# A change to a kernel

A Trainium2 kernel in Tile. Each change is traced through the code before it is run; then its result is given, and at the end why.

## The inputs

From the reference program:

~~~python
D_MODEL = 2048
BATCH = 1
SEQ = 512
DEPTH = 1
DEC_BATCH = 8
DEC_SEQ = 8
PAST_LEN = 1024
PAGE_SIZE = 128
N_RET_HEADS = 8
RET_DK = 128
RET_DV = 128
RET_CHUNK = 128
ROPE_BASE = 10000.0
N_DIFF_HEADS = 8
DIFF_D = 64
DIFF_DV = 2 * DIFF_D
Q_BLOCK = 128
N_BUCKETS = 32
MAX_EXACT = N_BUCKETS // 2
MAX_DISTANCE = 128
N_MEM = 256
N_XHEADS = 4
X_HEAD_DIM = 128
D_FF = -(-8 * D_MODEL // (3 * 256)) * 256
RMS_EPS = 1e-6
RET_W = N_RET_HEADS * RET_DV
DIFF_W = N_DIFF_HEADS * DIFF_DV
MIX_WIDTH = RET_W + DIFF_W
IN_COLS = (N_RET_HEADS * RET_DK, N_RET_HEADS * RET_DK, RET_W, RET_W,
           N_DIFF_HEADS * 2 * DIFF_D, N_DIFF_HEADS * 2 * DIFF_D, DIFF_W)
D_IN = sum(IN_COLS)
IN_SPLITS = tuple(int(v) for v in np.cumsum(IN_COLS)[:-1])
kernel_name = 'hymba_retention_diffattn_decoder_step'
~~~

The reference program's inputs, by name, type and shape:

~~~text
x_prompt: float32 [1, 512, 2048]
x_sample: float32 [8, 8, 2048]
cache_k: float32 [1, 80, 128, 8, 128]
cache_v: float32 [1, 80, 128, 8, 128]
state_ret: float32 [1, 8, 8, 128, 128]
cache_mem_k: float32 [1, 8, 256, 4, 128]
cache_mem_v: float32 [1, 8, 256, 4, 128]
page_table: int32 [8, 8]
mem_prompt: float32 [1, 256, 2048]
rel_bias: float32 [32, 8]
norm_pre_mix: float32 [1, 2048]
norm_post_mix: float32 [1, 2048]
norm_pre_x: float32 [1, 2048]
norm_post_x: float32 [1, 2048]
norm_pre_ffn: float32 [1, 2048]
norm_post_ffn: float32 [1, 2048]
norm_mem: float32 [1, 2048]
w_in: float32 [1, 2048, 7168]
w_out: float32 [1, 2048, 2048]
ret_gn: float32 [1, 1024]
diff_gn: float32 [1, 1024]
lam_q1: float32 [1, 64]
lam_k1: float32 [1, 64]
lam_q2: float32 [1, 64]
lam_k2: float32 [1, 64]
w_xq: float32 [1, 2048, 512]
w_xk: float32 [1, 2048, 512]
w_xv: float32 [1, 2048, 512]
w_xo: float32 [1, 512, 2048]
w_gate: float32 [1, 2048, 5632]
w_up: float32 [1, 2048, 5632]
w_down: float32 [1, 5632, 2048]
~~~

## The kernel

This version passes the check below. Parts that the changes do not touch are left out, as marked.

~~~python
import math
from contextlib import ExitStack
from types import SimpleNamespace
import numpy as np
import concourse.bacc as bacc
import concourse.bass as bass
import concourse.tile as tile
from concourse import mybir
from concourse._compat import with_exitstack
from concourse.bass_utils import run_bass_kernel_spmd
from concourse.masks import make_identity
F32 = mybir.dt.float32
F32R = mybir.dt.float32r
I32 = mybir.dt.int32
U32 = mybir.dt.uint32
AF = mybir.ActivationFunctionType
ALU = mybir.AluOpType
AX = mybir.AxisListType
PSUM = bass.MemoryType.PSUM
DRAM = bass.MemoryType.DRAM
P = 128
D = 2048
KT = D // P
TP, NB, TS = 512, 8, 8
NS = NB * TS
T = TP + NS
HN = T // 2
PAST = 1024
NPG = PAST // P
NPHYS = 80
NMEM = 256
XH = 4
DFF = 5632
FT = DFF // P
NFC = 5
EPS = 1e-6
LAM_INIT = 0.8 - 0.6 * math.exp(-0.3 * 0)
NEG = -1e30
BW = 640
GPM, GQM, GPX, GQX, GPF, GQF, GMEM, GRET, GDIF = 0, 16, 32, 48, 64, 80, 96, 112, 120
@with_exitstack
def step_kernel(ctx: ExitStack, tc: tile.TileContext, a: dict, o: dict):
    nc = tc.nc
    V, S, G, TE, SY = nc.vector, nc.scalar, nc.gpsimd, nc.tensor, nc.sync
    def act(out, in_, func, **kw):
        S.activation(out, in_, func, **kw)
    cp = ctx.enter_context(tc.tile_pool(name="cp", bufs=1))
    wp = ctx.enter_context(tc.tile_pool(name="wp", bufs=2))
    tg = ctx.enter_context(tc.tile_pool(name="tg", bufs=5))
    ap_ = ctx.enter_context(tc.tile_pool(name="acts", bufs=1))
    dp = ctx.enter_context(tc.tile_pool(name="dp", bufs=1, space=DRAM))
    ident = cp.tile([P, P], F32, name="ident")
    make_identity(nc, ident)
    ones = cp.tile([P, P], F32, name="ones")
    G.memset(ones, 1.0)
    epst = cp.tile([P, 1], F32, name="epst")
    G.memset(epst, EPS)
    gains = cp.tile([P, 128], F32, name="gains")
    SY.dma_start(gains, a["gains"])
    mixd = dp.tile([KT, P, T], F32, name="mixd")
    x1d = dp.tile([KT, P, T], F32, name="x1d")
    x2d = dp.tile([KT, P, T], F32, name="x2d")
    fd = dp.tile([FT, P, T], F32, name="fd")
    def bank(name):
        return pa.tile([P, 512], F32, tag="a", name=name)
    def t576(name):
        return tg.tile([P, T], F32, tag="t576", name=name)
    def halves(t):
        return t.rearrange("p (h n) -> p h n", h=2)
    def wraw(src, name, n=1024):
        raw = wp.tile([P, 1024], F32, tag="wraw", name=f"wr_{name}", bufs=3)
        SY.dma_start(raw[:, :n], src.rearrange("p a b -> p (a b)") if len(src.shape) == 3 else src)
        return raw[:, :n]
    def wsplit(raw, name, n=1024):
        hi = wp.tile([P, 1024], F32R, tag="whi", name=f"wh_{name}")[:, :n]
        act(hi, raw, AF.Copy)
        lo = wp.tile([P, 1024], F32R, tag="wlo", name=f"wl_{name}")[:, :n]
        V.tensor_tensor(lo, raw, hi.bitcast(F32), ALU.subtract)
        r = "p (k c) -> p k c"
        return hi.rearrange(r, c=P), lo.rearrange(r, c=P)
    def wload(src, name, n=1024):
        return wsplit(wraw(src, name, n), name, n)
    def split(hi, lo, src, gain=None):
        if gain is None:
            act(hi, src, AF.Copy)
            V.tensor_tensor(lo, src, hi.bitcast(F32), ALU.subtract)
        else:
            act(hi, src, AF.Copy, scale=gain)
            V.scalar_tensor_tensor(lo, src, gain, hi.bitcast(F32), ALU.mult, ALU.subtract)
    def xhalves(hi, lo):
        return (hi[:, :HN], lo[:, :HN]), (hi[:, HN:], lo[:, HN:])
    def mm3(outs, w, x, start, stop):
        whi, wlo = w
        for i, (ws, xi) in enumerate(((whi, 0), (whi, 1), (wlo, 0))):
            for po, h in outs:
                TE.matmul(po, ws, x[h][xi], start=start and i == 0, stop=stop and i == 2)
    def dpair(name):
        t = pd.tile([P, 2, 512], F32, tag="d", name=name)
        outs = [(t[:, 0, :HN], 0), (t[:, 1, :HN], 1)]
        return outs, [(t[:, :, :HN], halves)]
    def apair(name, bk=None):
        t0, t1 = (bk or bank)(name + "a"), (bk or bank)(name + "b")
        outs = [(t0[:, :HN], 0), (t1[:, :HN], 1)]
        return outs, [(t0[:, :HN], lambda t: t[:, :HN]), (t1[:, :HN], lambda t: t[:, HN:T])]
    def gemm_block(src, xs, evac, name, order=None):
        nk = len(xs)
        order = list(range(nk)) if order is None else order
        outs, parts = dpair(name)
        ws = None
        for i in range(nk):
            if i % 8 == 0:
                ws = wload(src[order[i] // 8], f"{name}_{i}")
            k = order[i]
            mm3(outs, (ws[0][:, k % 8, :], ws[1][:, k % 8, :]), xs[k], i == 0, i == nk - 1)
        evac(parts)
    def gemm_group(src, xs, evacs, name, order, prep, prs=None, pre=None, raw=None):
        nb = len(evacs)
        if prs is None:
# ... lines 119 to 134 left out
        for j in range(nb):
            evacs[j](prs[j][1] if raw is None else None)
    def raw_evac(dst, parts, eng=0):
        for i, (ps, vw) in enumerate(parts):
            if i % 2 < eng:
                V.tensor_copy(vw(dst), ps)
            else:
                act(vw(dst), ps, AF.Copy)
    def bcast_rstd(accs, out, n, width, tag, bk=None, dve=True):
        accs = accs if isinstance(accs, list) else [accs]
        bk = bk or bank
        cw = next(c for c in (128, 96, 64) if width % c == 0)
        nch = width // cw
        pr = bk(f"{tag}_pr")
        for i in range(nch):
            for j, acc in enumerate(accs):
                TE.matmul(
                    pr[:cw, i : i + 1],
                    acc[:, i * cw : (i + 1) * cw],
                    ones[:, 0:1],
                    start=j == 0,
                    stop=j == len(accs) - 1,
                )
        r = cp.tile([P, 8], F32, tag="rsm", name=f"{tag}_r", bufs=2)
        act(r[:cw, :nch], pr[:cw, :nch], AF.Sqrt, scale=1.0 / n, bias=epst[:cw])
        V.reciprocal(r[:cw, :nch], r[:cw, :nch])
        if dve:
            V.tensor_tensor(
                out[:cw].rearrange("p (c j) -> p c j", j=cw),
                ident[:cw, :cw].unsqueeze(1).to_broadcast([cw, nch, cw]),
                r[:cw, :nch].unsqueeze(2).to_broadcast([cw, nch, cw]),
                ALU.mult,
            )
        else:
            for i in range(nch):
                act(out[:cw, i * cw : (i + 1) * cw], ident[:cw, :cw], AF.Copy, scale=r[:cw, i : i + 1])
        nh = (width + 511) // 512
        w = width // nh
        pbs = [bk(f"{tag}_ps{i}") for i in range(nh)]
        for i in range(nh):
            TE.matmul(pbs[i][:, :w], ones[:cw], out[:cw, i * w : (i + 1) * w], start=True, stop=True)
        for i in range(nh):
            o_ = out[:, i * w : (i + 1) * w]
            if i == nh - 1 and dve:
                V.tensor_copy(o_, pbs[i][:, :w])
            else:
                act(o_, pbs[i][:, :w], AF.Copy)
    SL = [f"ac{i}" for i in range(32)] + [f"sx{i}" for i in range(24)]
    spool = {}
    def slot(i, name, dtype=F32):
        pool = ap_ if i < 32 else spool["s2"]
        return pool.tile([P, T], dtype, tag=SL[i], name=name)
    acts = [None] * KT
    def new_act(k, nm):
        hi, lo = slot(k, f"{nm}h{k}", F32R), slot(16 + k, f"{nm}l{k}", F32R)
        acts[k] = xhalves(hi, lo)
        return hi, lo
    NAT = list(range(KT))
    def opslot(op, st):
        return op * 8 + st
    O11, O2H, O2L, OAH, OAL, OBH, OBL = range(7)
    O21, OT2, OT1, OT3, OT4, O22 = range(1, 7)
    SO = [k for st in range(8) for k in (st, st + 8)]
    def hl(t):
        return t[:, :HN], t[:, HN:]
    def strassen_env(fp, fbank):
# ... lines 201 to 204 left out
        def w2(name):
            return fp.tile([P, 1024], F32, tag="wraw2", name=name, bufs=3)
        def mkpair(oh, ol, st, src, e0, e1):
            hi = slot(opslot(oh, st), f"oph{oh}_{st}", F32R)
            lo = slot(opslot(ol, st), f"opl{ol}_{st}", F32R)
            split(hi, lo, src)
            p = xhalves(hi, lo)
            ops[e0][st], ops[e1][st] = p
            return p
        def put_x(k, y, gain):
# ... lines 215 to 218 left out
            if k < 8:
# ... lines 220 to 222 left out
                p1 = hl(fp.tile([P, T], F32R, tag="b12", name=f"b12_{st}", bufs=2))
# ... lines 224 to 227 left out
        def build_t(st):
            b11, b12 = xgs[st][:, :HN], xgs[st][:, HN:]
            b21, b22 = xgs[st + 8][:, :HN], xgs[st + 8][:, HN:]
            ta = fp.tile([P, T], F32, tag="tt", name=f"ta{st}", bufs=2)
            tb = fp.tile([P, T], F32, tag="tt", name=f"tb{st}", bufs=2)
            V.tensor_tensor(ta[:, :HN], b12, b11, ALU.subtract)
            V.tensor_tensor(ta[:, HN:], b22, ta[:, :HN], ALU.subtract)
            V.tensor_tensor(tb[:, :HN], b22, b12, ALU.subtract)
            V.tensor_tensor(tb[:, HN:], b21, ta[:, HN:], ALU.subtract)
            mkpair(OAH, OAL, st, ta, OT1, OT2)
            mkpair(OBH, OBL, st, tb, OT3, OT4)
        def wsplit3(raw, name):
            i = wturn[0] % 3
            wturn[0] += 1
            if i < 2:
                return wsplit(raw, name)
            hi = fp.tile([P, 1024], F32R, tag="whi3", name=f"wh_{name}")
            act(hi, raw, AF.Copy)
            lo = fp.tile([P, 1024], F32R, tag="wlo3", name=f"wl_{name}")
            V.tensor_tensor(lo, raw, hi.bitcast(F32), ALU.subtract)
            r = "p (k c) -> p k c"
            return hi.rearrange(r, c=P), lo.rearrange(r, c=P)
        def strassen(b0, b1, nm):
            def raw2(name, src=None):
                t = w2(f"w2_{name}")
                if src is not None:
                    SY.dma_start(t, src.rearrange("p a b -> p (a b)"))
                return t
            X, Y, Z = fbank(f"X{nm}"), fbank(f"Y{nm}"), fbank(f"Z{nm}")
            def prod(bk, w, op, first):
                for st in range(8):
                    for i, (wx, xi) in enumerate(((0, 0), (0, 1), (1, 0))):
                        TE.matmul(
                            bk[:, :HN],
                            w[wx][:, st, :],
                            ops[op][st][xi],
                            start=first and st == 0 and i == 0,
                            stop=st == 7 and i == 2,
                            skip_group_check=True,
                        )
            def ctmp(name):
                return fp.tile([P, HN], F32, tag="ctmp", name=f"{name}{nm}", bufs=4)
# ... lines 270 to 299 left out
    with ExitStack() as pha:
        cA = pha.enter_context(tc.tile_pool(name="cA", bufs=1))
        rstd = cA.tile([P, T], F32, name="rstd")
        qd = dp.tile([8, P, T], F32, name="qd")
        gd = dp.tile([8, P, T], F32, name="gd")
        rawd = dp.tile([4, P, T], F32, name="rawd")
        kdec = cA.tile([P, 16], F32, name="kdec")
        bdm = cA.tile([NS, NB], F32, name="bdm")
        ph1 = pha.enter_context(ExitStack())
        spool["s2"] = ph1.enter_context(tc.tile_pool(name="s2a", bufs=1))
        fa = ph1.enter_context(tc.tile_pool(name="fa", bufs=1))
        pf1 = ph1.enter_context(tc.tile_pool(name="pf1", bufs=8, space=PSUM))
        def fb1(name):
            return pf1.tile([P, 512], F32, tag="f", name=name)
        e1 = strassen_env(fa, fb1)
        acc = fa.tile([P, T], F32, name="acc0")
        def prep_x(k):
            xk = t576(f"x{k}")
            SY.dma_start(xk, a["xT"][k])
            e1.put_x(k, xk, gains[:, GPM + k : GPM + k + 1])
            if k == 0:
                act(acc, xk, AF.Square)
            else:
                act(xk, xk, AF.Square)
                G.tensor_tensor(acc, acc, xk, ALU.add)
# ... lines 325 to 337 left out
        for st in range(8):
            e1.build_t(st)
        lamv = cA.tile([64, 4], F32, name="lamv")
        SY.dma_start(lamv, a["lam"])
        lamp = cA.tile([64, 2], F32, name="lamp")
# ... lines 343 to 345 left out
        lame = cA.tile([P, 2], F32, name="lame")
        act(lame, lps[:, :2], AF.Exp)
        ncoef = cA.tile([P, 2], F32, name="ncoef")
# ... lines 349 to 351 left out
        dgn = cA.tile([P, 8], F32, name="dgn")
# ... lines 353 to 357 left out
        io = cA.tile([P, 1], I32, name="io")
        G.iota(io, pattern=[[0, 1]], base=0, channel_multiplier=2)
        iof = cA.tile([P, 2], F32, name="iof")
# ... lines 361 to 363 left out
        for g in range(2):
            ix = cA.tile([P, NB * NPG], U32, name=f"idx{g}")
            V.tensor_scalar(ix, ptf, 256.0, iof[:, g : g + 1], ALU.mult, ALU.add)
            idx.append(ix)
        rb33 = cA.tile([33, 8], F32, name="rb33")
# ... lines 369 to 372 left out
        biasd = [dp.tile([P, BW], F32, name=f"biasd{h}") for h in range(8)]
        br8d = dp.tile([8, BW], F32, name="br8d")
        def prep_bias():
            row = e1.w2("brow")[:8, :BW]
            p0, p1 = fb1("bp0"), fb1("bp1")
            TE.matmul(p0[:8], rb33, ohp[:, :512], start=True, stop=True)
            TE.matmul(p1[:8, : BW - 512], rb33, ohp[:, 512:], start=True, stop=True)
            act(row[:, :512], p0[:8], AF.Copy)
            act(row[:, 512:], p1[:8, : BW - 512], AF.Copy)
            SY.dma_start(br8d, row)
            for h in range(8):
                SY.dma_start(biasd[h], br8d[h : h + 1, :].to_broadcast([P, BW]))
        rb4 = cA.tile([P, 8], F32, name="rb4")
        SY.dma_start(rb4, a["rel_bias4"])
        msel = cA.tile([P, 2, 32], F32, name="msel")
        SY.dma_start(msel, a["msel"])
        newm = cA.tile([P, 16], F32, name="newm")
# ... lines 390 to 392 left out
        selc = cA.tile([P, 64], F32, name="selc")
# ... lines 394 to 396 left out
        def gate_out(h, t):
            V.tensor_tensor(t, t, rstd, ALU.mult)
            act(t, t, AF.Silu)
            S.dma_start(gd[h], t)
        def fin_in(b, t):
            h = b % 8
            if b >= 48 or 40 <= b < 48:
                V.tensor_tensor(t, t, rstd, ALU.mult)
                S.dma_start(o["vT" if b >= 48 else "kT"][h], t)
            elif b >= 32:
                V.scalar_tensor_tensor(t, t, 0.125, rstd, ALU.mult, ALU.mult)
                S.dma_start(qd[h], t)
            elif b >= 24:
                gate_out(h, t)
            else:
                S.dma_start(rawd[3], t)
        units = [(32 + h, 40 + h) for h in range(8)] + [(48 + 2 * i, 49 + 2 * i) for i in range(4)]
        units += [(25, 26), (27, 28), (29, 30), (31, 1)]
        for n, (b0, b1) in enumerate(units):
            steps = e1.strassen(a["w_in"][b0], a["w_in"][b1], f"in{n}")
            next(steps)
            if n == 0:
                bcast_rstd(acc, rstd, D, T, "rs0", fb1, dve=False)
                gate_out(0, inr[3])
            ts = next(steps)
            if n == 1:
                prep_bias()
# ... lines 424 to 426 left out
        pctx = ctx.enter_context(ExitStack())
        pd = pctx.enter_context(tc.tile_pool(name="pd", bufs=2, space=PSUM))
        pa = pctx.enter_context(tc.tile_pool(name="pa", bufs=3, space=PSUM))
        pu_ = pctx.enter_context(tc.tile_pool(name="pu", bufs=1, space=PSUM))
        tA = pha.enter_context(tc.tile_pool(name="tA", bufs=2))
        def t512(name):
            return tA.tile([P, 512], F32, tag="t512", name=name, bufs=8)
        def small(name, w=2):
            return tA.tile([P, 8], F32, tag="small", name=name, bufs=8)[:, :w]
        def kvt(name, w=1024):
            return tA.tile([P, 1024], F32, tag="kv", name=name, bufs=4)[:, :w]
        for st in range(8):
            t = t576(f"xh{st}")
            SY.dma_start(t[:, :HN], a["xT"][st][:, HN:])
            p1 = hl(slot(opslot(OAH, st), f"xh{st}", F32R))
# ... lines 442 to 448 left out
        msb = [None, None]
        def evac_mul(dst, parts, src):
            for ps, vw in parts:
                V.tensor_tensor(vw(dst), ps, vw(src), ALU.mult)
        def prep_samples(g):
            qbd[g] = tA.tile([P, NB * 128 + 16], F32, tag="qbd", name=f"qbd{g}", bufs=1)
            G.memset(qbd[g], 0.0)
            kts[g] = tA.tile([P, 4, NS], F32, tag="kts", name=f"kts{g}", bufs=1)
            vts[g] = tA.tile([NS, 4, P], F32, tag="vts", name=f"vts{g}", bufs=1)
            msb[g] = tA.tile([P, 4, NS], F32, tag="msb", name=f"msb{g}", bufs=1)
            qv = qbd[g][:, 16:].rearrange("p (b h c) -> p b h c", b=NB, h=4)
            pvs = sbank(f"vns{g}")
            for hh in range(4):
                h = 4 * g + hh
                qs = tA.tile([P, 2, NS], F32, tag="qs", name=f"qs{h}", bufs=2)
# ... lines 464 to 471 left out
        def load_bias(h):
            tb = t512(f"tb{h}")
            d = biasd[h]
            SY.dma_start(tb, bass.AP(tensor=d.tensor, offset=d.offset + 127, ap=[[BW - 1, P], [1, 512]]))
            return tb
        def prep_sample_bias(g):
            near = tA.tile([P, 512], F32, tag="near", name=f"near{g}", bufs=1)
            wt = tA.tile([P, 128], F32, tag="wt", name=f"wt{g}", bufs=1)
            G.memset(wt, NEG)
            p0, p1 = bank(f"sb0_{g}"), bank(f"sb1_{g}")
            for i in range(2):
                ohs = kvt(f"ohs{g}_{i}", 520)
                SY.dma_start(ohs, a["oh_s"][i])
                lt = tA.tile([P, 4, 32], F32, tag="lt", name=f"lt{g}_{i}", bufs=1)
# ... lines 486 to 501 left out
            return near, wt
        def norm_rows(on, src, ss):
            act(ss, ss, AF.Sqrt, scale=1.0 / P, bias=epst)
            V.reciprocal(ss, ss)
            V.tensor_tensor(
                on.rearrange("p (c v) -> p c v", c=4),
                src.rearrange("p (c v) -> p c v", c=4),
                ss.unsqueeze(2).to_broadcast([P, 4, P]),
                ALU.mult,
            )
        def to_cols(on, nm):
            pt = bank(f"nt_{nm}")
            for i in range(4):
                TE.transpose(pt[:, i * P : (i + 1) * P], on[:, i * P : (i + 1) * P], ident)
            return pt
        def norm_store(on, ss, dst, gcol, nm):
            norm_rows(on, on, ss)
            pt = to_cols(on, nm)
            om = t512(f"om_{nm}")
            act(om, pt, AF.Copy, scale=gcol)
            S.dma_start(dst, om)
        def diff_prompt(h):
            q, k, v = (tA.tile([P, TP], F32, tag=f"p{c}", name=f"p{c}{h}", bufs=1) for c in "qkv")
# ... lines 525 to 529 left out
            pv = bank(f"vn{h}")
            for i in range(4):
                TE.transpose(pv[:, i * P : (i + 1) * P], v[:, i * P : (i + 1) * P], ident)
            vn = t512(f"vn{h}")
            V.tensor_copy(vn, pv)
            on = t512(f"on{h}")
            ss = small(f"ss{h}", 4)
            for qb in range(4):
                nk = P * (qb + 1)
                mx, nmx, sm, cf = (small(f"{n}{h}_{qb}") for n in ("mx", "nm", "sm", "cf"))
                pr = []
                for m in range(2):
                    ps = bank(f"s{h}_{qb}_{m}")
                    rows = slice(64 * m, 64 * m + 64)
                    TE.matmul(ps[:, :nk], q[rows, qb * P : (qb + 1) * P], k[rows, :nk], start=True, stop=True)
                    st = t512(f"p{h}_{qb}_{m}")
                    V.tensor_tensor_reduce(
                        st[:, :nk], ps[:, :nk], tb[:, 512 - nk :], 1.0, -3e38, ALU.add, ALU.max, mx[:, m : m + 1]
# ... lines 548 to 560 left out
                pt = bank(f"at{h}_{qb}")
                for i in range(qb + 1):
                    TE.transpose(pt[:, i * P : (i + 1) * P], pr[0][:, i * P : (i + 1) * P], ident)
                at = t512(f"at{h}_{qb}")
                act(at[:, :nk], pt[:, :nk], AF.Copy)
                po = bank(f"po{h}_{qb}")
                for i in range(qb + 1):
                    TE.matmul(
                        po[:, :P], at[:, i * P : (i + 1) * P], vn[:, i * P : (i + 1) * P], start=i == 0, stop=i == qb
                    )
                V.tensor_copy(on[:, qb * P : (qb + 1) * P], po[:, :P])
                sq = tA.tile([P, P], F32, tag="ssq", name=f"sq{h}_{qb}", bufs=1)
                act(sq, po[:, :P], AF.Square, accum_out=ss[:, qb : qb + 1])
            norm_store(on, ss, mixd[8 + h][:, :TP], dgn[:, h : h + 1], f"d{h}")
        def kv_load(src, b, g, c, name):
            t = kvt(name).rearrange("p (j n) -> p j n", j=2)
            for j in range(2):
                pg = b * NPG + 2 * c + j
                G.indirect_dma_start(
                    t[:, j, :], None, src, bass.IndirectOffsetOnAxis(ap=idx[g][:, pg : pg + 1], axis=0)
                )
            return t
        def sbank(name):
            return pu_.tile([P, 512], F32, tag="u", name=name)
        def ssmall(name, w=2):
            return tA.tile([P, 8], F32, tag="smallu", name=name, bufs=8)[:, :w]
        def sample_pair(b0, g):
            nm = f"u{g}_{b0}"
            near, wt = sbias[g]
            pr = tA.tile([P, PAST + NS], F32, tag="sp", name=f"p{nm}", bufs=1)
            mx = ssmall(f"mx{nm}", 3)
            def qcols(bb, hh):
                c0 = ((b0 + bb) * 4 + hh) * 32 + 16 * (1 - bb)
                return qbd[g][:, c0 : c0 + 32]
# ... lines 595 to 633 left out
            nmx, sm, cs = ssmall(f"nm{nm}", 1), ssmall(f"sm{nm}", 1), tA.tile([P, 64], F32, tag="cs", name=f"cs{nm}")
# ... lines 635 to 643 left out
            at = tA.tile([P, 9 * 64 + 24], F32, tag="sat", name=f"at{nm}", bufs=1)
# ... lines 645 to 671 left out
            sq = tA.tile([P, P], F32, tag="ssq2", name=f"sq{nm}", bufs=1)
# ... lines 673 to 677 left out
            ob = tA.tile([P, 2, P], F32, tag="ob", name=f"ob{nm}", bufs=1)
# ... lines 679 to 697 left out
        def prep_ret():
            rt = tA.tile([P, 2 * T], F32, name="rot", bufs=1)
            rot[0], rot[1] = rt[:, :T], rt[:, T:]
            SY.dma_start(rot[0], a["rotc"])
            SY.dma_start(rot[1], a["rots"])
            V.tensor_tensor(rot[0], rot[0], rstd, ALU.mult)
            V.tensor_tensor(rot[1], rot[1], rstd, ALU.mult)
        def ev_rot(dst, nm):
            def f(parts):
                t1 = t576(f"rt_{nm}")
                for ps, vw in parts:
                    V.tensor_tensor(vw(dst), ps, vw(rot[0]), ALU.mult)
                    V.tensor_tensor(vw(t1)[0:64], ps[64:128], vw(rot[1])[64:128], ALU.mult)
                    V.tensor_tensor(vw(t1)[64:128], ps[0:64], vw(rot[1])[0:64], ALU.mult)
                G.tensor_tensor(dst, dst, t1, ALU.add)
            return f
        def ret_dense(h):
            q = tA.tile([P, T], F32, tag="q", name=f"rq{h}")
            k = tA.tile([P, T], F32, tag="k", name=f"rk{h}")
            v = tA.tile([P, T], F32, tag="v", name=f"rv{h}", bufs=1)
            def loaded(i, nm):
                t = t576(nm)
                SY.dma_start(t, rawd[i])
                return [(t, lambda x: x)]
            if h == 0:
                ev_rot(q, "q0")(loaded(0, "lq0"))
                ev_rot(k, "k0")(loaded(1, "lk0"))
                evac_mul(v, loaded(2, "lv0"), rstd)
                return q, k, v
            if h == 1:
                ev_rot(q, "q1")(loaded(3, "lq1"))
            else:
                gemm_block(a["w_in"][h], acts, ev_rot(q, f"q{h}"), f"rq{h}")
            gemm_block(a["w_in"][8 + h], acts, ev_rot(k, f"k{h}"), f"rk{h}", NAT if h > 1 else NAT[8:] + NAT[:8])
            gemm_block(a["w_in"][16 + h], acts, lambda parts: evac_mul(v, parts, rstd), f"rv{h}")
            return q, k, v
        def ret_head(h, q, k, v):
            gam = 1.0 - 2.0 ** (-5.0 - h)
            cd, g8 = gam**128, gam**8
            rc = tA.tile([P, 384], F32, tag="rc", name=f"rc{h}")
            SY.dma_start(rc, a["retc"][h])
            s0 = tA.tile([P, NB, P], F32, tag="s0", name=f"s0_{h}", bufs=1)
            SY.dma_start(s0, a["state"][h])
            pk, pv = bank(f"rkn{h}"), bank(f"rvn{h}")
            for i in range(4):
                TE.transpose(pk[:, i * P : (i + 1) * P], k[:, i * P : (i + 1) * P], ident)
                TE.transpose(pv[:, i * P : (i + 1) * P], v[:, i * P : (i + 1) * P], ident)
            kn, vn = t512(f"rkn{h}"), t512(f"rvn{h}")
            V.tensor_scalar(kn, pk, kdec[:, h : h + 1], None, ALU.mult)
            act(vn, pv, AF.Copy)
            pss = bank(f"rsn{h}")
            TE.transpose(pss[:NS, 0:P], k[:, TP:], ident)
            TE.transpose(pss[:NS, P : 2 * P], v[:, TP:], ident)
            TE.matmul(pss[:NS, 256:320], k[:, TP:], q[:, TP:], start=True, stop=True)
            kns = tA.tile([NS, P], F32, tag="kns", name=f"kns{h}", bufs=1)
            vns = tA.tile([NS, P], F32, tag="vns", name=f"vns{h}", bufs=1)
            V.tensor_scalar(kns, pss[:NS, 0:P], kdec[:NS, 8 + h : 9 + h], None, ALU.mult)
            V.tensor_copy(vns, pss[:NS, P : 2 * P])
            scs = tA.tile([NS, NS], F32, tag="scs", name=f"scs{h}", bufs=1)
            V.tensor_tensor(scs, pss[:NS, 256:320], rc[:NS, 256:320], ALU.mult)
            pc = bank(f"rsc{h}")
            for i in range(4):
                cs = slice(i * P, (i + 1) * P)
                TE.matmul(pc[:, cs], k[:, cs], q[:, cs], start=True, stop=True)
            sc = t512(f"rsc{h}")
            V.tensor_tensor(
                sc.rearrange("p (c j) -> p c j", c=4),
                pc.rearrange("p (c j) -> p c j", c=4),
                rc[:, 0:128].unsqueeze(1).to_broadcast([P, 4, P]),
                ALU.mult,
            )
            qd = t576(f"qd{h}")
            G.tensor_tensor(
                qd[:, :TP].rearrange("p (c j) -> p c j", c=4),
                q[:, :TP].rearrange("p (c j) -> p c j", c=4),
                rc[:, 128:256].unsqueeze(1).to_broadcast([P, 4, P]),
                ALU.mult,
            )
            G.tensor_tensor(qd[:, TP:], q[:, TP:], rc[:, 320:384], ALU.mult)
            pst = bank(f"rst{h}")
            for i in range(4):
                cs = slice(i * P, (i + 1) * P)
                TE.matmul(pst[:, cs], kn[:, cs], vn[:, cs], start=True, stop=True)
            st = t512(f"rst{h}")
            V.tensor_copy(st[:, 0:P], pst[:, 0:P])
            for i in range(1, 4):
                V.scalar_tensor_tensor(
                    st[:, i * P : (i + 1) * P],
                    st[:, (i - 1) * P : i * P],
                    cd,
                    pst[:, i * P : (i + 1) * P],
                    ALU.mult,
                    ALU.add,
                )
            S.dma_start(o["retp"][h], st[:, 3 * P :])
            po = bank(f"ro{h}")
            for i in range(4):
                cs = slice(i * P, (i + 1) * P)
                TE.matmul(po[:, cs], sc[:, cs], vn[:, cs], start=True, stop=i == 0)
                if i > 0:
                    TE.matmul(po[:, cs], qd[:, cs], st[:, (i - 1) * P : i * P], start=False, stop=True)
            ss = small(f"rss{h}", 4)
            on = t512(f"ron{h}")
            for i in range(4):
                sq = tA.tile([P, P], F32, tag="ssq", name=f"rsq{h}_{i}", bufs=1)
                act(sq, po[:, i * P : (i + 1) * P], AF.Square, accum_out=ss[:, i : i + 1])
            norm_rows(on, po, ss)
            gcol = gains[:, GRET + h : GRET + h + 1]
            pt = to_cols(on, f"r{h}")
            om = tA.tile([P, T], F32, tag="om", name=f"rom{h}", bufs=1)
            act(om[:, :TP], pt, AF.Copy, scale=gcol)
            pos = bank(f"ros{h}")
            TE.matmul(pos[:, :NS], vns, scs, start=True, stop=False)
            for b in range(NB):
                TE.matmul(
                    pos[:, 8 * b : 8 * b + 8],
                    s0[:, b, :],
                    qd[:, TP + 8 * b : TP + 8 * b + 8],
# ... lines 816 to 818 left out
            sq = tA.tile([P, P], F32, tag="ssq", name=f"rsqs{h}", bufs=1)
            act(sq[:, :NS], pos[:, :NS], AF.Square)
            rs = tA.tile([P, NS], F32, tag="rs64", name=f"rs64_{h}", bufs=1)
            bcast_rstd(sq[:, :NS], rs, P, NS, f"hr{h}")
            V.scalar_tensor_tensor(om[:, TP:], pos[:, :NS], gcol, rs, ALU.mult, ALU.mult)
            vbd = tA.tile([NS, NB, P], F32, tag="vbd", name=f"vbd{h}", bufs=1)
            V.tensor_tensor(
# ... lines 826 to 830 left out
            for i in range(2):
                pu = bank(f"ru{h}_{i}")
                TE.matmul(pu, kns, vbd[:, 4 * i : 4 * i + 4, :], start=True, stop=True)
                s0v = s0[:, 4 * i : 4 * i + 4, :].rearrange("p b v -> p (b v)")
                V.scalar_tensor_tensor(s0v, s0v, g8, pu, ALU.mult, ALU.add)
            S.dma_start(o["rets"][h], s0)
            return om
        def ret_gate(h, om):
            gt = t576(f"rg{h}")
            SY.dma_start(gt, gd[h])
            V.tensor_tensor(gt, gt, om, ALU.mult)
            if h == 7:
                hi, lo = new_act(7, "mx")
                split(hi, lo, gt)
            else:
                S.dma_start(mixd[h], gt)
# ... lines 847 to 849 left out
        for h in range(8):
# ... lines 851 to 855 left out
            sample_pair(2 * (h % 4), h // 4)
            om = ret_head(h, *r)
            ret_gate(h, om)
    bctx = ctx.enter_context(ExitStack())
    m0 = ctx.enter_context(ExitStack())
    m0p = m0.enter_context(tc.tile_pool(name="m0", bufs=1))
    yctx = ExitStack()
    yp = yctx.enter_context(tc.tile_pool(name="yp", bufs=1))
    korder = list(range(8, 16)) + list(range(8))
    def prep_mix(k):
        if k == 7:
            return
        m = t576(f"mx{k}")
        SY.dma_start(m, mixd[k])
        hi, lo = new_act(k, "mx")
        split(hi, lo, m)
    def post_evac(dst, acc, g0):
        def mk(j):
            def f(parts):
                y = dst(j)
                sq = acc if j == 0 else t576(f"psq{g0}_{j}")
                for ps, vw in parts:
                    act(vw(sq), ps, AF.Square)
                for ps, vw in parts:
                    act(vw(y), ps, AF.Copy, scale=gains[:, g0 + j : g0 + j + 1])
                if j > 0:
                    (V if j == KT - 1 else G).tensor_tensor(acc, acc, sq, ALU.add)
            return f
        return mk
    acc1 = yp.tile([P, T], F32, name="acc1")
    acc2 = m0p.tile([P, T], F32, name="acc2")
    rsb = yp.tile([P, T], F32, name="rsb")
    xr = [yp.tile([P, T], F32, tag=f"xr{k}", name=f"xr{k}") for k in range(KT)]
    mk = post_evac(lambda j: xr[j], acc1, GQM)
    gemm_group(a["w_out_g"], acts, [mk(j) for j in range(2)], "wo0", korder, prep_mix)
    mp = yctx.enter_context(tc.tile_pool(name="mp", bufs=1))
    macc = mp.tile([P, NMEM], F32, name="macc")
    mrs = mp.tile([P, NMEM], F32, name="mrs")
    mact = []
    def prep_mem():
        for k in range(KT):
            mt = t576(f"mt{k}")
            SY.dma_start(mt[:, :NMEM], a["memT"][k])
            mhl = mp.tile([P, 2, NMEM], F32R, name=f"mhl{k}")
            split(mhl[:, 0, :], mhl[:, 1, :], mt[:, :NMEM], gains[:, GMEM + k : GMEM + k + 1])
            mact.append(((mhl[:, 0, :], mhl[:, 1, :]),))
            if k == 0:
                act(macc, mt[:, :NMEM], AF.Square)
            else:
                act(mt[:, NMEM : 2 * NMEM], mt[:, :NMEM], AF.Square)
                G.tensor_tensor(macc, macc, mt[:, NMEM : 2 * NMEM], ALU.add)
    mkT, mvn = [], []
    def mem_block(j):
        po = pd.tile([P, 2, 512], F32, tag="d", name=f"mem{j}")[:, 0, :NMEM]
# ... lines 910 to 914 left out
        t = m0p.tile([P, NMEM], F32, tag=f"mk{j}" if j < 4 else "mvt", name=f"mkv{j}")
# ... lines 916 to 919 left out
        else:
# ... lines 921 to 923 left out
            vn = m0p.tile([P, NMEM], F32, name=f"mvn{j}")
# ... lines 925 to 933 left out
    bcast_rstd(acc1, rsb, D, T, "rsb1")
    def add_dram(y, src, direct):
        if direct:
            t = t576("xk")
            SY.dma_start(t, src)
            V.tensor_tensor(y, y, t, ALU.add)
        else:
            G.dma_start(y, src, accum_op=ALU.add)
# ... lines 942 to 954 left out
    rsx = m0p.tile([P, T], F32, name="rsx")
    xqs = m0p.tile([P, XH, NS + 24], F32, name="xqs")
    G.memset(xqs[:, :, NS:], 0.0)
    xq = [None] * XH
    u0 = pu_.tile([P, 512], F32, tag="u", name="xq_u")
# ... lines 960 to 969 left out
    def ev_xq_raw(h):
        def f(_):
            V.tensor_tensor(xq[h], xq[h], rsx, ALU.mult)
            V.tensor_copy(xqs[:, h, :NS], xq[h][:, TP:])
        return f
# ... lines 975 to 987 left out
    def cl(name):
        i = cti[0]
        cti[0] += 1
        if i < KT:
            return yp.tile([P, T], F32, tag=f"xr{i}", name=name)[:, :512]
        return slot(ctl[i % len(ctl)], name)[:, :512]
    def ct(name):
        i = ctl[(cti[1] + 16) % len(ctl)]
        cti[1] += 1
        return slot(i, name)[:, :512]
# ... lines 998 to 1003 left out
    xos = m0p.tile([P, XH, NS], F32, name="xos")
    SC = 128.0**-0.5
    def small2(name, w):
        return m0p.tile([P, 8], F32, tag="sm2", name=name, bufs=8)[:, :w]
    def softmax_rows(ps, pr, n, nm):
        nmx, sm = small2(f"m{nm}", n), small2(f"z{nm}", n)
        V.tensor_reduce(nmx, ps, AX.X, ALU.max, negate=True)
        V.tensor_scalar(nmx, nmx, SC, None, ALU.mult)
        for j in range(n):
            act(pr[j], ps[:, j, :], AF.Exp, scale=SC, bias=nmx[:, j : j + 1], accum_out=sm[:, j : j + 1])
        V.reciprocal(sm, sm)
        return sm
    def cross_sample(b0):
        nm = f"s{b0}"
# ... lines 1018 to 1030 left out
        ps = pu_.tile([P, 512], F32, tag="u", name=f"xss{b0}")
# ... lines 1032 to 1045 left out
        pt = bank(f"yt{b0}")
# ... lines 1047 to 1050 left out
        po = bank(f"yo{b0}")
# ... lines 1052 to 1071 left out
    def cross_prompt(h):
        ps = pd.tile([P, 2, 512], F32, tag="d", name=f"xs{h}")
        for qb in range(4):
# ... lines 1075 to 1084 left out
        pt = [bank(f"xt{h}_{k}") for k in range(2)]
# ... lines 1086 to 1099 left out
        po = bank(f"xo{h}")
# ... lines 1101 to 1115 left out
    dsq = m0p.tile([P, 1], F32, name="dsq")
# ... lines 1117 to 1121 left out
    spool["s2"] = ctx.enter_context(tc.tile_pool(name="s2", bufs=1))
    fp = ctx.enter_context(tc.tile_pool(name="fp", bufs=1))
    acc3 = fp.tile([P, T], F32, name="acc3")
    acc4 = fp.tile([P, T], F32, name="acc4")
    rsf = fp.tile([P, T], F32, name="rsf")
    def w2(name):
        return fp.tile([P, 1024], F32, tag="wraw2", name=name, bufs=3)
    yslot = {}
    free = [opslot(op, 7) for op in range(7)] + [opslot(op, 6) for op in range(7)]
    for st in range(6, -1, -1):
# ... lines 1132 to 1134 left out
    def ydst(j):
        yx[j] = slot(yslot[j], f"yx{j}") if j in yslot else w2(f"yx{j}")[:, :T]
        return yx[j]
    mk = post_evac(ydst, acc3, GQX)
    for j in range(KT):
        outs, parts = dpair(f"xo_{j}")
# ... lines 1141 to 1147 left out
    pf = ctx.enter_context(tc.tile_pool(name="pf", bufs=8, space=PSUM))
    def fbank(name):
        return pf.tile([P, 512], F32, tag="f", name=name)
    bcast_rstd(acc3, rsf, D, T, "rsb2", fbank)
    e2 = strassen_env(fp, fbank)
    def prep_b2(k):
        ym = yx[k]
        y = t576(f"ym2_{k}")
        V.tensor_tensor(y, ym, rsf, ALU.mult)
        add_dram(y, x1d[k], k in (0, 8))
        e2.put_x(k, y, gains[:, GPF + k : GPF + k + 1])
        S.dma_start(x2d[k], y)
        if k == 0:
            act(acc4, y, AF.Square)
        else:
            act(ym, y, AF.Square)
            G.tensor_tensor(acc4, acc4, ym, ALU.add)
# ... lines 1165 to 1167 left out
    def ev_gate(i):
        def f(_):
            V.tensor_tensor(gut[2 * i], gut[2 * i], rsf, ALU.mult)
            act(gut[2 * i], gut[2 * i], AF.Silu)
        return f
    def ev_up(i):
        def f(_):
            u = gut[2 * i + 1]
            V.tensor_tensor(u, u, rsf, ALU.mult)
            V.tensor_tensor(u, u, gut[2 * i], ALU.mult)
            S.dma_start(fd[i], u)
        return f
# ... lines 1180 to 1189 left out
    for st in range(8):
# ... lines 1191 to 1210 left out
    ORD = [O11, OAH, OAL, OBH, OBL, O2H, O2L]
# ... lines 1212 to 1216 left out
    def load_f(c, n):
        fs = []
        for i in range(n):
            t = t576(f"f{c}_{i}")
            SY.dma_start(t, fd[c * 8 + i])
            hi = slot(fsl[c % 2][2 * i], f"fh{c}_{i}", F32R)
            lo = slot(fsl[c % 2][2 * i + 1], f"fl{c}_{i}", F32R)
            split(hi, lo, t)
            fs.append((hi, lo))
        return fs
# ... lines 1227 to 1251 left out
    SPL = 320
    cols = [slice(0, SPL), slice(SPL, T)]
    held = iter(sfree[:16])
    def w2r(name):
        return fp.tile([P, 1024], F32R, tag="wraw2", name=name, bufs=3)
    def last_w(l):
# ... lines 1258 to 1269 left out
        elif l == 1:
            hi, lo = w2r("wh_dl1"), fp.tile([P, 1024], F32R, tag="wlo3", name="wl_dl1")
        elif l == 7:
            hi = fp.tile([P, 1024], F32R, tag="whi3", name="wh_dl7")
            lo = None
        else:
            hi = wp.tile([P, 1024], F32R, tag="whi", name=f"wh_dl{l}")
            lo = wp.tile([P, 1024], F32R, tag="wlo", name=f"wl_dl{l}")
# ... lines 1278 to 1289 left out
    def final_norm(h):
        hs = cols[h]
        n = hs.stop - hs.start
        bcast_rstd([accy[:, hs], accb[:, hs]], rsy[:, hs], D, n, f"rsy{h}", fbank)
        for k in range(KT):
            y = ys[k][:, hs]
            V.scalar_tensor_tensor(y, y, gains[:, GQF + k : GQF + k + 1], rsy[:, hs], ALU.mult, ALU.mult)
            (V if k % 4 == 3 else G).tensor_tensor(y, y, x2[k][:, hs], ALU.add)
            (SY if k % 2 else S).dma_start(o["yT"][k][:, hs], y)
# ... lines 1299 to 1324 left out
    pos = np.concatenate([np.arange(TP)] + [PAST + np.arange(TS)] * NB).astype(f4)
# ... lines 1326 to 1330 left out
    sc = 128.0**-0.5
    i = np.arange(128)
    rc = np.zeros((8, 128, 384), np.float64)
# ... lines 1334 to 1340 left out
        same = (j // 8)[None, :] == (j // 8)[:, None]
# ... lines 1342 to 1348 left out
    def bucket(n):
        n = np.maximum(n, 0)
        nf = np.maximum(n, 1).astype(f4)
        lrg = 16 + (np.log(nf / f4(16)) / f4(math.log(8)) * f4(16)).astype(np.int32)
        return np.where(n < 16, n, np.minimum(lrg, 31))
# ... lines 1354 to 1381 left out
def _wblocks(w, rows=8):
    k, n = w.shape
    return np.ascontiguousarray(
        w.reshape(k // (rows * P), rows, P, n // P, P).transpose(3, 0, 2, 1, 4)
    )
def _wgroup(ws, order):
    w = np.stack([v.reshape(KT, P, P)[order] for v in ws])
    nb = len(ws)
    return np.ascontiguousarray(
        w.reshape(nb, KT // 2, 2, P, P).transpose(1, 3, 0, 2, 4).reshape(KT // 2, P, nb * 2, P)
    )
def kernel(**inp):
    n = {k: np.asarray(v) for k, v in inp.items()}
    perm = np.concatenate([np.arange(0, 128, 2), np.arange(1, 128, 2)])
    A = {}
# ... lines 1397 to 1400 left out
    for nm in ("norm_pre_mix", "norm_post_mix", "norm_pre_x", "norm_post_x", "norm_pre_ffn", "norm_post_ffn", "norm_mem"):
# ... lines 1402 to 1408 left out
    A["rel_bias4"] = np.tile(n["rel_bias"], (4, 1))
    w = n["w_in"][0]
    pc = np.arange(w.shape[1])
# ... lines 1412 to 1456 left out
    aps = {k: nc.dram_tensor(k, v.shape, mybir.dt.from_np(v.dtype), kind="ExternalInput").ap() for k, v in A.items()}
    ops = {k: nc.dram_tensor("o_" + k, s, F32, kind="ExternalOutput").ap() for k, s in outs.items()}
# ... lines 1459 to 1461 left out
    R = {k: np.asarray(res["o_" + k]) for k in outs}
# ... lines 1463 to 1467 left out
    rs = R["rets"][:, inv].transpose(2, 0, 1, 3)
# ... lines 1469 to 1483 left out
~~~

## The check

Each version is built for the chip and then run in the instruction-level simulator with its race detector on. The run must end, and the outputs must be finite and agree with the reference within bounds. A version can fail by a data race, a semaphore race, a deadlock, NaN or inf, wrong values, a read of memory that it has not written, or a refusal by the build. The simulator fills memory that was never written with NaN and refuses most reads of bytes that still belong to an earlier tile. Tile gives a tile its slot at its first write; tiles of one tag take their slots in the order in which the code first writes them, while other ready work may be reordered; a deadlock over slots is found when the kernel is built.

## Change 1, to the kernel above

~~~diff
--- before.py
+++ after.py
@@ -424,13 +424,34 @@
             for b, t in zip((b0, b1), ts):
                 fin_in(b, t)
         ph1.close()
-        pctx = ctx.enter_context(ExitStack())
-        pd = pctx.enter_context(tc.tile_pool(name="pd", bufs=2, space=PSUM))
-        pa = pctx.enter_context(tc.tile_pool(name="pa", bufs=3, space=PSUM))
-        pu_ = pctx.enter_context(tc.tile_pool(name="pu", bufs=1, space=PSUM))
+        pda = pha.enter_context(tc.tile_pool(name="pda", bufs=3, space=PSUM))
+        paa = pha.enter_context(tc.tile_pool(name="paa", bufs=3, space=PSUM))
+        pua = pha.enter_context(tc.tile_pool(name="pua", bufs=1, space=PSUM))
+        pra = pha.enter_context(tc.tile_pool(name="pra", bufs=1, space=PSUM))
+        def bank_a(name):
+            return paa.tile([P, 512], F32, tag="a", name=name)
+        def rbank(name):
+            return pra.tile([P, 512], F32, tag="r", name=name)
+        def half_block(src, xs, evac, name, order=NAT):
+            ps = [None, None]
+            ws = []
+            for c in range(2):
+                ws = wload(src[order[8 * c] // 8], f"{name}_{c}")
+                for h in range(2):
+                    if c == 0:
+                        ps[h] = pda.tile([P, 512], F32, tag="d", name=f"{name}_{h}")
+                    for i in range(8):
+                        k = order[8 * c + i]
+                        w = (ws[0][:, k % 8, :], ws[1][:, k % 8, :])
+                        mm3([(ps[h][:, :HN], h)], w, xs[k], c == 0 and i == 0, c == 1 and i == 7)
+            evac([(ps[0][:, :HN], lambda t: t[:, :HN]), (ps[1][:, :HN], lambda t: t[:, HN:T])])
         tA = pha.enter_context(tc.tile_pool(name="tA", bufs=2))
         def t512(name):
-            return tA.tile([P, 512], F32, tag="t512", name=name, bufs=8)
+            return tA.tile([P, 512], F32, tag="t512", name=name, bufs=6)
+        def r512(name):
+            return tA.tile([P, 512], F32, tag="r512", name=name, bufs=4)
+        def rsmall(name, w=2):
+            return tA.tile([P, 8], F32, tag="smallr", name=name, bufs=2)[:, :w]
         def small(name, w=2):
             return tA.tile([P, 8], F32, tag="small", name=name, bufs=8)[:, :w]
         def kvt(name, w=1024):
@@ -478,7 +499,7 @@
             near = tA.tile([P, 512], F32, tag="near", name=f"near{g}", bufs=1)
             wt = tA.tile([P, 128], F32, tag="wt", name=f"wt{g}", bufs=1)
             G.memset(wt, NEG)
-            p0, p1 = bank(f"sb0_{g}"), bank(f"sb1_{g}")
+            p0, p1 = bank_a(f"sb0_{g}"), bank_a(f"sb1_{g}")
             for i in range(2):
                 ohs = kvt(f"ohs{g}_{i}", 520)
                 SY.dma_start(ohs, a["oh_s"][i])
@@ -509,8 +530,8 @@
                 ss.unsqueeze(2).to_broadcast([P, 4, P]),
                 ALU.mult,
             )
-        def to_cols(on, nm):
-            pt = bank(f"nt_{nm}")
+        def to_cols(on, nm, bk=None):
+            pt = (bk or bank_a)(f"nt_{nm}")
             for i in range(4):
                 TE.transpose(pt[:, i * P : (i + 1) * P], on[:, i * P : (i + 1) * P], ident)
             return pt
@@ -527,7 +548,7 @@
             SY.dma_start(v, o["vT"][h][:, :TP])
             g, hh = h // 4, h % 4
             tb = load_bias(h)
-            pv = bank(f"vn{h}")
+            pv = bank_a(f"vn{h}")
             for i in range(4):
                 TE.transpose(pv[:, i * P : (i + 1) * P], v[:, i * P : (i + 1) * P], ident)
             vn = t512(f"vn{h}")
@@ -539,7 +560,7 @@
                 mx, nmx, sm, cf = (small(f"{n}{h}_{qb}") for n in ("mx", "nm", "sm", "cf"))
                 pr = []
                 for m in range(2):
-                    ps = bank(f"s{h}_{qb}_{m}")
+                    ps = bank_a(f"s{h}_{qb}_{m}")
                     rows = slice(64 * m, 64 * m + 64)
                     TE.matmul(ps[:, :nk], q[rows, qb * P : (qb + 1) * P], k[rows, :nk], start=True, stop=True)
                     st = t512(f"p{h}_{qb}_{m}")
@@ -558,12 +579,12 @@
                 V.scalar_tensor_tensor(
                     pr[0][:, :nk], pr[1][:, :nk], cf[:, 1:2], pr[0][:, :nk], ALU.mult, ALU.add
                 )
-                pt = bank(f"at{h}_{qb}")
+                pt = bank_a(f"at{h}_{qb}")
                 for i in range(qb + 1):
                     TE.transpose(pt[:, i * P : (i + 1) * P], pr[0][:, i * P : (i + 1) * P], ident)
                 at = t512(f"at{h}_{qb}")
                 act(at[:, :nk], pt[:, :nk], AF.Copy)
-                po = bank(f"po{h}_{qb}")
+                po = bank_a(f"po{h}_{qb}")
                 for i in range(qb + 1):
                     TE.matmul(
                         po[:, :P], at[:, i * P : (i + 1) * P], vn[:, i * P : (i + 1) * P], start=i == 0, stop=i == qb
@@ -581,7 +602,7 @@
                 )
             return t
         def sbank(name):
-            return pu_.tile([P, 512], F32, tag="u", name=name)
+            return pua.tile([P, 512], F32, tag="u", name=name)
         def ssmall(name, w=2):
             return tA.tile([P, 8], F32, tag="smallu", name=name, bufs=8)[:, :w]
         def sample_pair(b0, g):
@@ -727,25 +748,25 @@
             if h == 1:
                 ev_rot(q, "q1")(loaded(3, "lq1"))
             else:
-                gemm_block(a["w_in"][h], acts, ev_rot(q, f"q{h}"), f"rq{h}")
-            gemm_block(a["w_in"][8 + h], acts, ev_rot(k, f"k{h}"), f"rk{h}", NAT if h > 1 else NAT[8:] + NAT[:8])
-            gemm_block(a["w_in"][16 + h], acts, lambda parts: evac_mul(v, parts, rstd), f"rv{h}")
+                half_block(a["w_in"][h], acts, ev_rot(q, f"q{h}"), f"rq{h}")
+            half_block(a["w_in"][8 + h], acts, ev_rot(k, f"k{h}"), f"rk{h}", NAT if h > 1 else NAT[8:] + NAT[:8])
+            half_block(a["w_in"][16 + h], acts, lambda parts: evac_mul(v, parts, rstd), f"rv{h}")
             return q, k, v
         def ret_head(h, q, k, v):
             gam = 1.0 - 2.0 ** (-5.0 - h)
             cd, g8 = gam**128, gam**8
-            rc = tA.tile([P, 384], F32, tag="rc", name=f"rc{h}")
+            rc = tA.tile([P, 384], F32, tag="rc", name=f"rc{h}", bufs=1)
             SY.dma_start(rc, a["retc"][h])
             s0 = tA.tile([P, NB, P], F32, tag="s0", name=f"s0_{h}", bufs=1)
             SY.dma_start(s0, a["state"][h])
-            pk, pv = bank(f"rkn{h}"), bank(f"rvn{h}")
+            pk, pv = rbank(f"rkn{h}"), rbank(f"rvn{h}")
             for i in range(4):
                 TE.transpose(pk[:, i * P : (i + 1) * P], k[:, i * P : (i + 1) * P], ident)
                 TE.transpose(pv[:, i * P : (i + 1) * P], v[:, i * P : (i + 1) * P], ident)
-            kn, vn = t512(f"rkn{h}"), t512(f"rvn{h}")
+            kn, vn = r512(f"rkn{h}"), r512(f"rvn{h}")
             V.tensor_scalar(kn, pk, kdec[:, h : h + 1], None, ALU.mult)
             act(vn, pv, AF.Copy)
-            pss = bank(f"rsn{h}")
+            pss = rbank(f"rsn{h}")
             TE.transpose(pss[:NS, 0:P], k[:, TP:], ident)
             TE.transpose(pss[:NS, P : 2 * P], v[:, TP:], ident)
             TE.matmul(pss[:NS, 256:320], k[:, TP:], q[:, TP:], start=True, stop=True)
@@ -755,11 +776,11 @@
             V.tensor_copy(vns, pss[:NS, P : 2 * P])
             scs = tA.tile([NS, NS], F32, tag="scs", name=f"scs{h}", bufs=1)
             V.tensor_tensor(scs, pss[:NS, 256:320], rc[:NS, 256:320], ALU.mult)
-            pc = bank(f"rsc{h}")
+            pc = rbank(f"rsc{h}")
             for i in range(4):
                 cs = slice(i * P, (i + 1) * P)
                 TE.matmul(pc[:, cs], k[:, cs], q[:, cs], start=True, stop=True)
-            sc = t512(f"rsc{h}")
+            sc = r512(f"rsc{h}")
             V.tensor_tensor(
                 sc.rearrange("p (c j) -> p c j", c=4),
                 pc.rearrange("p (c j) -> p c j", c=4),
@@ -774,11 +795,11 @@
                 ALU.mult,
             )
             G.tensor_tensor(qd[:, TP:], q[:, TP:], rc[:, 320:384], ALU.mult)
-            pst = bank(f"rst{h}")
+            pst = rbank(f"rst{h}")
             for i in range(4):
                 cs = slice(i * P, (i + 1) * P)
                 TE.matmul(pst[:, cs], kn[:, cs], vn[:, cs], start=True, stop=True)
-            st = t512(f"rst{h}")
+            st = r512(f"rst{h}")
             V.tensor_copy(st[:, 0:P], pst[:, 0:P])
             for i in range(1, 4):
                 V.scalar_tensor_tensor(
@@ -790,23 +811,23 @@
                     ALU.add,
                 )
             S.dma_start(o["retp"][h], st[:, 3 * P :])
-            po = bank(f"ro{h}")
+            po = rbank(f"ro{h}")
             for i in range(4):
                 cs = slice(i * P, (i + 1) * P)
                 TE.matmul(po[:, cs], sc[:, cs], vn[:, cs], start=True, stop=i == 0)
                 if i > 0:
                     TE.matmul(po[:, cs], qd[:, cs], st[:, (i - 1) * P : i * P], start=False, stop=True)
-            ss = small(f"rss{h}", 4)
-            on = t512(f"ron{h}")
+            ss = rsmall(f"rss{h}", 4)
+            on = r512(f"ron{h}")
             for i in range(4):
-                sq = tA.tile([P, P], F32, tag="ssq", name=f"rsq{h}_{i}", bufs=1)
+                sq = tA.tile([P, P], F32, tag="ssqr", name=f"rsq{h}_{i}", bufs=1)
                 act(sq, po[:, i * P : (i + 1) * P], AF.Square, accum_out=ss[:, i : i + 1])
             norm_rows(on, po, ss)
             gcol = gains[:, GRET + h : GRET + h + 1]
-            pt = to_cols(on, f"r{h}")
-            om = tA.tile([P, T], F32, tag="om", name=f"rom{h}", bufs=1)
+            pt = to_cols(on, f"r{h}", rbank)
+            om = t576(f"rom{h}")
             act(om[:, :TP], pt, AF.Copy, scale=gcol)
-            pos = bank(f"ros{h}")
+            pos = rbank(f"ros{h}")
             TE.matmul(pos[:, :NS], vns, scs, start=True, stop=False)
             for b in range(NB):
                 TE.matmul(
@@ -816,10 +837,10 @@
                     start=False,
                     stop=b == NB - 1,
                 )
-            sq = tA.tile([P, P], F32, tag="ssq", name=f"rsqs{h}", bufs=1)
+            sq = tA.tile([P, P], F32, tag="ssqr", name=f"rsqs{h}", bufs=1)
             act(sq[:, :NS], pos[:, :NS], AF.Square)
             rs = tA.tile([P, NS], F32, tag="rs64", name=f"rs64_{h}", bufs=1)
-            bcast_rstd(sq[:, :NS], rs, P, NS, f"hr{h}")
+            bcast_rstd(sq[:, :NS], rs, P, NS, f"hr{h}", lambda n, it=iter((pos[:, 128:256], pos[:, 256:384])): next(it))
             V.scalar_tensor_tensor(om[:, TP:], pos[:, :NS], gcol, rs, ALU.mult, ALU.mult)
             vbd = tA.tile([NS, NB, P], F32, tag="vbd", name=f"vbd{h}", bufs=1)
             V.tensor_tensor(
@@ -829,7 +850,7 @@
                 ALU.mult,
             )
             for i in range(2):
-                pu = bank(f"ru{h}_{i}")
+                pu = rbank(f"ru{h}_{i}")
                 TE.matmul(pu, kns, vbd[:, 4 * i : 4 * i + 4, :], start=True, stop=True)
                 s0v = s0[:, 4 * i : 4 * i + 4, :].rearrange("p b v -> p (b v)")
                 V.scalar_tensor_tensor(s0v, s0v, g8, pu, ALU.mult, ALU.add)
@@ -856,6 +877,10 @@
             sample_pair(2 * (h % 4), h // 4)
             om = ret_head(h, *r)
             ret_gate(h, om)
+    pctx = ctx.enter_context(ExitStack())
+    pd = pctx.enter_context(tc.tile_pool(name="pd", bufs=2, space=PSUM))
+    pa = pctx.enter_context(tc.tile_pool(name="pa", bufs=3, space=PSUM))
+    pu_ = pctx.enter_context(tc.tile_pool(name="pu", bufs=1, space=PSUM))
     bctx = ctx.enter_context(ExitStack())
     m0 = ctx.enter_context(ExitStack())
     m0p = m0.enter_context(tc.tile_pool(name="m0", bufs=1))
~~~

### Trace

1. Hunks in order.
 - Pools: `pd`/`pa`/`pu_` leave phase A. `pda` 3, `paa` 3, `pua` 1 and `pra` 1 PSUM tiles arrive, with `bank_a`, `rbank` and `half_block`. Tag `t512` drops from 8 to 6 slots; tags `r512` (4) and `smallr` (2) are new.
 - `prep_sample_bias`, `to_cols`, `diff_prompt`: `bank` becomes `bank_a`; `to_cols` gains `bk`. `sbank` uses `pua`.
 - `ret_dense`: `gemm_block` becomes `half_block`.
 - `ret_head`: `rc` gets `bufs=1`, banks come from `rbank`, tiles from `r512`/`rsmall`/`ssqr`. `om` moves to tag `t576`, and `bcast_rstd` is handed slices of `pos`.
 - After the loop: `pctx`, `pd`, `pa`, `pu_` are created.

2. PSUM space. A `[P, 512]` F32 tile is 2 KiB, one bank. Phase A takes 3+3+1+1 = 8 banks, and the Trainium skill gives 8 per partition. `ph1.close()` precedes, so `pf1`'s eight are free. The later `pd` (2×2 banks) + 3 + 1 = 8 open at the indentation of `bctx`, outside `with ExitStack() as pha`, so phase A's banks are gone by then.

3. Names. `bank` and `dpair` close over `pa` and `pd`, now bound only after phase A. Does a printed phase A line still call them? `prep_sample_bias`, `diff_prompt`, `to_cols`, `ret_head` and `ret_dense` are all converted; `bcast_rstd` gets `fb1` for `rs0` and the lambda for `hr`. Parts of `sample_pair`, `prep_samples`, `prep_sample_bias` and the head loop are left out; nothing printed leaves a stale call.

4. `half_block`, by hand. c=0: `order[0]//8` is 0 for NAT and 1 for `NAT[8:]+NAT[:8]`, and the eight k's all lie in that block, so `k % 8` picks the right weights. h=0 writes `ps[0]`, i=0 with start; h=1 writes `ps[1]`. At c=1, i=7 `mm3` stops on its third term. That makes 2×8×3 = 48 matmuls per half, each in its own bank, so neither start clears the other's bits. The operand `xs[k][h][xi]` matches what `xhalves` builds. The evac views cover 0:288 and 288:576. With three `d` slots, the next block's first half takes the spare and its second waits on an evacuation that depends only on finished matmuls.

5. One `r` slot, two tiles: `pk, pv = rbank(...), rbank(...)`. The loop writes pk[0], pv[0], pk[1], ... Does pv[0] wait for pk's release while pk[1..3] sit behind it on TensorE? pk's release needs its four transposes and `V.tensor_scalar(kn, pk, ...)`. None reads `pv`. The first write of `pv` is held for the slot, but the pk transposes are ready and write a tile that already has its slot; the code order of first writes within a tag does not bind them, so they may be scheduled ahead. Then kn is written, pk releases, and the four pv transposes follow. There is no cycle.

6. The rest of the `r` chain. pss is released by kns, vns, scs; pc by sc; pst by the st copies; po by the squares and `norm_rows`; nt by `act(om[:, :TP], pt, ...)`; pos by the `om[:, TP:]` write; each pu by its `s0v` update. Does any tile need a later one while alive? po needs sc, vn, qd, st, all in SBUF; nt needs `on`, computed from po. Each precedes its successor.

7. `pos` slices. NS=64 gives cw=64, nch=1, nh=1, so `bk` is called for `_pr` and `_ps0`: two calls against a two-element iterator. The `_pr` matmul writes column 128 of rows 0:64 with start; `_ps0` writes columns 256:320 with start. Does this spoil `pos[:, :NS]`, read afterwards? The Trainium skill's PSUM page says a first matmul clears bits over the bank, not data. The sample sum ended with `stop=b == NB - 1`, and no later matmul adds into columns 0:64, so its data survives. Collisions: ScalarE's square of pos and TensorE's next write hit one bank, but the matmul reads `sq`, and same-tensor bank accesses are serialized. The Sqrt read of column 128 precedes `_ps0` by data; the `_ps0` copy and the final read are both VectorE. `V.scalar_tensor_tensor(om[:, TP:], pos[:, :NS], gcol, rs, ...)` has a single PSUM tensor input.

8. `r512`, 4 slots: kn, vn, sc, st are alive together at `V.tensor_copy(st...)`. `on` comes fifth; kn is finished after the four pst matmuls, which precede st. The next head's kn needs another release: vn and sc after po, st after po and the `retp` store. It drains.

9. `t512`, 6 slots: tb, vn, on persist; per qb there are two p tiles and `at`, a total of 6. For qb=1 the first p tile needs qb=0's p1 (free after the combine), p0 (after the transposes) or `at` (after po). All occur without qb=1. Strict rotation would hand out tb's live slot, but slots come from a free pool. The store's `om_` finds p slots free.

10. `om` on `t576`, 5 slots. qd, om and gt can be live together in a head: three. Phase A t1 tiles end at their GpSimd add, and loaded tiles at their evacuation. No holder needs more than five; the unprinted loop lines cannot be counted. `act(om[:, :TP])` and the `om[:, TP:]` write fill all 576 columns before `V.tensor_tensor(gt, gt, om, ...)`.

11. `rc` single: the next load waits for `qd`'s GpSimd reads and the scs/sc reads, all earlier. `smallr` holds one tile per head and `ss` is filled column by column through `accum_out`. `ssqr` is written before each read of it.

12. SBUF growth per partition: t512 −4096, r512 +8192, smallr +64, rc −1536, om −2304, ssqr +512, a net +832 B. Printed sum: cp 1632, wp 28672, tg 11520, acts 73728, cA 3776, tA 93152, together 212480 B. The limit is about 208 KiB, leaving a few hundred bytes for unprinted tiles. The full total cannot be formed; this stays the chief doubt.

13. Weighing. No ordering or value fault appears. The riskiest new access is the `pos` slices sharing a bank with a live result, closed by start clearing bits only and by same-tensor bank serialization. The interleaved pk/pv pair closes because pk's transposes need nothing from pv. SBUF tightness is the residual risk, a build refusal if it bites. The forecast is a pass.

Verdict before the run: it passes the check (chance of passing: 70 in 100).

### Result

The version passed the check.

## Why change 1 passed

A near version deadlocked:

~~~text
DeadlockException: Deadlock detected!
Tile s0_1_5923 (needed by I-5924, InstDMACopy from kernel.py::761) is waiting for a slot of tag 's0' of pool 'tA' (bufs=1); all of that tag's slots are held by s0_0_5151.
Tile rc2_6804 (needed by I-6805, InstDMACopy from kernel.py::759) is waiting for a slot of tag 'rc' of pool 'tA' (bufs=1); all of that tag's slots are held by rc1_5921.
Tile hr0_pr_5239 (needed by I-5240, InstMatmult from kernel.py::151) is waiting for a slot of tag 'r' of pool 'pra' (bufs=1); all of that tag's slots are held by ros0_5226.
[cut]
~~~

From that version to this one:

~~~diff
--- before.py
+++ after.py
@@ -841,5 +841,5 @@
             act(sq[:, :NS], pos[:, :NS], AF.Square)
             rs = tA.tile([P, NS], F32, tag="rs64", name=f"rs64_{h}", bufs=1)
-            bcast_rstd(sq[:, :NS], rs, P, NS, f"hr{h}", rbank)
+            bcast_rstd(sq[:, :NS], rs, P, NS, f"hr{h}", lambda n, it=iter((pos[:, 128:256], pos[:, 256:384])): next(it))
             V.scalar_tensor_tensor(om[:, TP:], pos[:, :NS], gcol, rs, ALU.mult, ALU.mult)
             vbd = tA.tile([NS, NB, P], F32, tag="vbd", name=f"vbd{h}", bufs=1)
~~~

The weak place is `bcast_rstd(sq[:, :NS], rs, P, NS, ...)` in `ret_head`. It runs while `pos` is alive: `V.scalar_tensor_tensor(om[:, TP:], pos[:, :NS], gcol, rs, ...)` reads `pos` afterwards and needs `rs`, the result of that call. Tag `r` of pool `pra` has one slot.

The near version passed `rbank`, so `hr0_pr` asked for a new `r` tile. The message names the pair: `hr0_pr_5239` waits, and `ros0_5226` holds the slot. `ros0` could be released only after a read that depends on `hr0_pr`, which is a cycle. The waits on `s0` and `rc` are likely downstream: the last uses of `s0_0` come after this point in the code, in the `pu` loop and the store.

The lambda hands out `pos[:, 128:256]` and `pos[:, 256:384]` instead. `bcast_rstd` calls `bk` twice (nh = 1), so two views suffice and no new tile of tag `r` is requested. The matmuls write column 128 and columns 256:320, clear of the live 0:64. By the PSUM page, `first_mm` clears bits and not data, and no later matmul accumulates into 0:64.

The deciding rule, that a first write waits until a slot of its tag is free, comes from the message and the stated check.

On a chip. No chip run of this version is shown, and a pass in the simulator leaves that open.

The trace in hindsight. The forecast was right. Two statements are off, and neither changes the verdict. Step 8 says that `kn` and `st` are alive together at `V.tensor_copy(st...)`, although, as the same step says, the last readers of `kn` are the four `pst` matmuls, which precede `st`. Step 4 says that an evacuation depends only on finished matmuls, but it also needs slots for what it writes, such as the single slot of tag `v` and, in `ev_rot`, a `t576` tile. Step 7 decided it: two calls, two views, and columns 0:64 keep their data. It weighed those slices for bits and bank collisions, but did not state their main purpose: a fresh `r` tile there would wait on `pos` itself. Step 6 walked the `r` chain without testing `pos` across `bcast_rstd`.

Step 12 recounts correctly: net 832 B, printed sum 212480 B, a few hundred bytes under about 208 KiB. The pass settles that the unprinted tiles fit, and that the `pk`/`pv` pair of step 5, the six `t512` slots and the four `r512` slots do not deadlock. Steps 3, 10 and 12 met left-out lines. Step 9 assumed a free pool in place of strict rotation.

To carry over. When a chain of PSUM tiles is moved to a one-slot tag, check each helper called while one of them is still to be read: if the helper takes a new tile of that tag and the later read needs its result, the build deadlocks, whereas views of the live tile ask for no slot.
